# Fewer probability transposes per head, and a reordered hand-over between the last key job, the output-weight split and the late attention steps

A Trainium2 kernel in raw Bass, reviewed for correctness before it was run.

## The reference

~~~python
import jax
import jax.numpy as jnp
from jax import lax
import numpy as np
D_MODEL = 1024
BATCH = 1
SEQ = 512
DEPTH = 2
HEAD_DIM = 64
N_HEADS_A = 8
N_HEADS_B = 8
WIDTH_A = N_HEADS_A * HEAD_DIM
WIDTH_B = N_HEADS_B * HEAD_DIM
DILATED_CONFIGS = ((128, 1), (512, 4), (2048, 16))
SEG = 128
Q_BLOCK = 128
RET_HEADS = 4
RET_QK_DIM = D_MODEL // RET_HEADS
RET_V_DIM = 2 * D_MODEL // RET_HEADS
RET_CHUNK = 128
MLP_HIDDEN = 4 * D_MODEL
RMS_EPS = 1e-6
GN_EPS = 1e-6
EVEN_IN = 3 * WIDTH_A + 3 * WIDTH_B + N_HEADS_B
ODD_IN = 6 * D_MODEL
N_EVEN = (DEPTH + 1) // 2
N_ODD = DEPTH // 2
kernel_name = "hybrid_dilated_fox_retention_trunk"
def _rms_norm(x, g):
    xf = x.astype(jnp.float32)
    y = xf * lax.rsqrt(jnp.mean(xf * xf, axis=-1, keepdims=True) + RMS_EPS)
    return (y * g.astype(jnp.float32)).astype(x.dtype)
def _split_heads(t, n):
    b, s, _ = t.shape
    return t.reshape(b, s, n, -1).transpose(0, 2, 1, 3)
def _merge_heads(t):
    b, h, s, e = t.shape
    return t.transpose(0, 2, 1, 3).reshape(b, s, h * e)
def _alibi_slopes(n):
    return 2.0 ** (-8.0 * (jnp.arange(n, dtype=jnp.float32) + 1.0) / n)
def _retention_gammas(n):
    return 1.0 - 2.0 ** (-5.0 - jnp.arange(n, dtype=jnp.float32))
def _to_streams(t, dilation, padded_len):
    b, h, s, e = t.shape
    t = jnp.pad(t, ((0, 0), (0, 0), (0, padded_len - s), (0, 0)))
    t = t.reshape(b, h, padded_len // dilation, dilation, e)
    t = jnp.swapaxes(t, 2, 3)
    return t.reshape(b, h, dilation, padded_len // (dilation * SEG), SEG, e)
def _from_streams(t, s):
    b, h, d, n, _, e = t.shape
    t = t.reshape(b, h, d, n * SEG, e)
    t = jnp.swapaxes(t, 2, 3).reshape(b, h, d * n * SEG, e)
    return t[:, :, :s]
def _dilated_branch(q, k, v, slopes, window, dilation):
    b, h, s, dh = q.shape
    n_steps = window // dilation
    span = dilation * SEG
    padded = -(-s // span) * span
    qs = _to_streams(q, dilation, padded)
    ks = _to_streams(k, dilation, padded)
    vs = _to_streams(v, dilation, padded)
    n_blk = qs.shape[3]
    prev_pad = ((0, 0), (0, 0), (0, 0), (1, 0), (0, 0), (0, 0))
    kk = jnp.concatenate([jnp.pad(ks, prev_pad)[:, :, :, :-1], ks], axis=4)
    vv = jnp.concatenate([jnp.pad(vs, prev_pad)[:, :, :, :-1], vs], axis=4)
    scores = jnp.einsum("bhrnqe,bhrnke->bhrnqk", qs, kk,
                        preferred_element_type=jnp.float32) * (dh ** -0.5)
    qi = jnp.arange(SEG)[:, None]
    ki = jnp.arange(2 * SEG)[None, :]
    steps = qi + SEG - ki
    band = (steps >= 0) & (steps <= n_steps)
    has_prev = (jnp.arange(n_blk) > 0)[:, None, None] | (ki >= SEG)[None]
    valid = band[None] & has_prev
    dist = (steps * dilation).astype(jnp.float32)
    logits = scores - slopes[None, :, None, None, None, None] * dist
    logits = jnp.where(valid, logits, -jnp.inf)
    m = jnp.max(logits, axis=-1, keepdims=True)
    p = jnp.exp(logits - m)
    den = jnp.sum(p, axis=-1, keepdims=True)
    o = jnp.einsum("bhrnqk,bhrnke->bhrnqe", p, vv.astype(jnp.float32)) / den
    lse = m + jnp.log(den)
    return _from_streams(o, s), _from_streams(lse, s)[..., 0]
def _dilated_attention(q, k, v, slopes):
    outs, lses = [], []
    for window, dilation in DILATED_CONFIGS:
        o, l = _dilated_branch(q, k, v, slopes, window, dilation)
        outs.append(o)
        lses.append(l)
    w = jax.nn.softmax(jnp.stack(lses, axis=0), axis=0)
    return jnp.einsum("gbhs,gbhse->bhse", w, jnp.stack(outs, axis=0))
def _forgetting_attention(q, k, v, log_f):
    b, h, s, dh = q.shape
    c = jnp.cumsum(log_f, axis=-1)
    nb = s // Q_BLOCK
    qb = q.reshape(b, h, nb, Q_BLOCK, dh).transpose(2, 0, 1, 3, 4)
    cb = c.reshape(b, h, nb, Q_BLOCK).transpose(2, 0, 1, 3)
    kpos = jnp.arange(s)
    vf = v.astype(jnp.float32)
    def block(args):
        i, q_i, c_i = args
        sc = jnp.einsum("bhqe,bhke->bhqk", q_i, k,
                        preferred_element_type=jnp.float32) * (dh ** -0.5)
        sc = sc + c_i[..., None] - c[:, :, None, :]
        qpos = i * Q_BLOCK + jnp.arange(Q_BLOCK)
        sc = jnp.where(kpos[None, :] <= qpos[:, None], sc, -jnp.inf)
        p = jax.nn.softmax(sc, axis=-1)
        return jnp.einsum("bhqk,bhke->bhqe", p, vf)
    o = lax.map(block, (jnp.arange(nb), qb, cb))
    return o.transpose(1, 2, 0, 3, 4).reshape(b, h, s, dh)
def _retention(q, k, v, gammas):
    b, h, s, dk = q.shape
    dv = v.shape[-1]
    C = RET_CHUNK
    n = s // C
    q = q.astype(jnp.float32)
    k = k.astype(jnp.float32) * (dk ** -0.5)
    v = v.astype(jnp.float32)
    log_g = jnp.log(gammas)
    idx = jnp.arange(C, dtype=jnp.float32)
    rel = idx[:, None] - idx[None, :]
    decay_in = jnp.where(rel >= 0, jnp.exp(log_g[:, None, None] * jnp.maximum(rel, 0.0)), 0.0)
    q_dec = jnp.exp(log_g[:, None] * (idx + 1.0))[None, :, :, None]
    k_dec = jnp.exp(log_g[:, None] * (C - 1.0 - idx))[None, :, :, None]
    chunk_dec = jnp.exp(log_g * C)[None, :, None, None]
    def chunks(t):
        return t.reshape(b, h, n, C, t.shape[-1]).transpose(2, 0, 1, 3, 4)
    def step(state, inp):
        q_i, k_i, v_i = inp
        inner = jnp.einsum("bhqd,bhkd->bhqk", q_i, k_i) * decay_in
        o = (jnp.einsum("bhqk,bhkv->bhqv", inner, v_i)
             + jnp.einsum("bhqd,bhdv->bhqv", q_i, state) * q_dec)
        state = chunk_dec * state + jnp.einsum("bhkd,bhkv->bhdv", k_i * k_dec, v_i)
        return state, o
    state0 = jnp.zeros((b, h, dk, dv), jnp.float32)
    _, o = lax.scan(step, state0, (chunks(q), chunks(k), chunks(v)))
    return o.transpose(1, 2, 0, 3, 4).reshape(b, h, s, dv)
def _even_mixer(h, w_in, b_f, w_out, slopes):
    proj = h @ w_in
    cuts = [WIDTH_A, 2 * WIDTH_A, 3 * WIDTH_A,
            3 * WIDTH_A + WIDTH_B, 3 * WIDTH_A + 2 * WIDTH_B, 3 * WIDTH_A + 3 * WIDTH_B]
    qa, ka, va, qb, kb, vb, f_logit = jnp.split(proj, cuts, axis=-1)
    oa = _dilated_attention(_split_heads(qa, N_HEADS_A), _split_heads(ka, N_HEADS_A),
                            _split_heads(va, N_HEADS_A), slopes)
    log_f = jax.nn.log_sigmoid(f_logit.astype(jnp.float32) + b_f.astype(jnp.float32))
    ob = _forgetting_attention(_split_heads(qb, N_HEADS_B), _split_heads(kb, N_HEADS_B),
                               _split_heads(vb, N_HEADS_B), jnp.swapaxes(log_f, 1, 2))
    o = jnp.concatenate([_merge_heads(oa), _merge_heads(ob)], axis=-1).astype(h.dtype)
    return o @ w_out
def _odd_mixer(h, w_in, w_out, gammas):
    proj = h @ w_in
    q, k, v, g = jnp.split(proj, [D_MODEL, 2 * D_MODEL, 4 * D_MODEL], axis=-1)
    o = _retention(_split_heads(q, RET_HEADS), _split_heads(k, RET_HEADS),
                   _split_heads(v, RET_HEADS), gammas)
    mu = jnp.mean(o, axis=-1, keepdims=True)
    var = jnp.mean(jnp.square(o - mu), axis=-1, keepdims=True)
    o = _merge_heads((o - mu) * lax.rsqrt(var + GN_EPS))
    y = (jax.nn.silu(g.astype(jnp.float32)) * o).astype(h.dtype)
    return y @ w_out
def _squared_relu_mlp(h, w1, w2):
    return jnp.square(jax.nn.relu(h @ w1)) @ w2
def setup_inputs(seed: int = 0) -> dict:
    key = jax.random.key(seed)
    ks = jax.random.split(key, 12)
    f32 = jnp.float32
    out_scale = (2.0 * DEPTH) ** -0.5
    def dense(k, shape, fan_in, scale=1.0):
        return jax.random.normal(k, shape, f32) * (scale * fan_in ** -0.5)
    return {
        "x": jax.random.normal(ks[0], (BATCH, SEQ, D_MODEL), f32),
        "norm_mix_g": 1.0 + 0.02 * jax.random.normal(ks[1], (DEPTH, D_MODEL), f32),
        "norm_ffn_g": 1.0 + 0.02 * jax.random.normal(ks[2], (DEPTH, D_MODEL), f32),
        "even_w_in": dense(ks[3], (N_EVEN, D_MODEL, EVEN_IN), D_MODEL),
        "even_b_f": 2.0 + 0.5 * jax.random.normal(ks[4], (N_EVEN, N_HEADS_B), f32),
        "even_w_out": dense(ks[5], (N_EVEN, WIDTH_A + WIDTH_B, D_MODEL), WIDTH_A + WIDTH_B, out_scale),
        "odd_w_in": dense(ks[6], (N_ODD, D_MODEL, ODD_IN), D_MODEL),
        "odd_w_out": dense(ks[7], (N_ODD, 2 * D_MODEL, D_MODEL), 2 * D_MODEL, out_scale),
        "ffn_w_in": dense(ks[8], (DEPTH, D_MODEL, MLP_HIDDEN), D_MODEL),
        "ffn_w_out": dense(ks[9], (DEPTH, MLP_HIDDEN, D_MODEL), MLP_HIDDEN, out_scale),
        "final_g": 1.0 + 0.02 * jax.random.normal(ks[10], (D_MODEL,), f32),
    }
def reference(x, norm_mix_g, norm_ffn_g, even_w_in, even_b_f, even_w_out,
              odd_w_in, odd_w_out, ffn_w_in, ffn_w_out, final_g):
    slopes = _alibi_slopes(N_HEADS_A)
    gammas = _retention_gammas(RET_HEADS)
    for layer in range(DEPTH):
        h = _rms_norm(x, norm_mix_g[layer])
        if layer % 2 == 0:
            i = layer // 2
            x = x + _even_mixer(h, even_w_in[i], even_b_f[i], even_w_out[i], slopes)
        else:
            i = layer // 2
            x = x + _odd_mixer(h, odd_w_in[i], odd_w_out[i], gammas)
        h = _rms_norm(x, norm_ffn_g[layer])
        x = x + _squared_relu_mlp(h, ffn_w_in[layer], ffn_w_out[layer])
    return _rms_norm(x, final_g)
_drawn_inputs = setup_inputs
def setup_inputs(seed=0):
    import zlib
    import numpy as np
    out = dict(_drawn_inputs(seed))
    spreads = {}
    factors = {'norm_mix_g': 3.677, 'norm_ffn_g': 3.289, 'final_g': 2.927}
    for name, (base, spread) in spreads.items():
        noise = np.random.default_rng([zlib.crc32(name.encode()), seed]).standard_normal(out[name].shape)
        drawn = base * np.exp(spread * noise) if base else spread * noise
        out[name] = jnp.asarray(drawn.astype(out[name].dtype))
    for name, factor in factors.items():
        out[name] = (out[name] * factor).astype(out[name].dtype)
    return out
~~~

## The kernel before

This version passed the check below.

Parts that the change does not touch are left out, as marked.

~~~python
from contextlib import ExitStack
import numpy as np
import concourse.bass as bass
from concourse import mybir
F32 = mybir.dt.float32
F32R = mybir.dt.float32r
BF16 = mybir.dt.bfloat16
F16 = mybir.dt.float16
ALU = mybir.AluOpType
ACT = mybir.ActivationFunctionType
P = 128
S = 512
D = 1024
TT = S // P
KT = D // P
HD = 64
WA = 512
NHEAD = 16
NFOX = 8
RH = 4
HID = 4096
CHUNKS = HID // D
EPS = 1e-6
PASSES = ((0, 0), (0, 1), (1, 0))
NEG = -1e30
BIG = 3.0e38
PAN_O = 8
JOB_O = 4 * PAN_O + 1
DEV_O = 9
A11, A12, S1, S4, S2, S3, A22 = ("A11", "A12", "S1", "S4", "S2", "S3", "A22")
B11, B21, T1, B22, T2, T3, T4 = ("B11", "B21", "T1", "B22", "T2", "T3", "T4")
FIRST = ((A11, B11), (A12, B21), (S1, T1), (S4, B22), (S2, T2), (S3, T3), (A22, T4))
SECOND = ((A11, B11), (S1, T1), (A12, B21), (S4, B22), (S2, T2), (S3, T3), (A22, T4))
VALUES = (tuple(b for _, b in FIRST), tuple(b for _, b in SECOND))
PRODUCTS = ((0, True, (-1, 6), (-1, 2), (1, 0), False),
# ... lines 36 to 41 left out
W_SLOTS = 3
A_SLOTS = 3
PAIRS = ((0, 1), (2, 3))
SECTIONS = [("mlp", s) for s in range(2 * CHUNKS)]
# ... lines 46 to 48 left out
SECTION = {section: n for n, section in enumerate(SECTIONS)}
QK_ORDER = ((A11, B11, "X"), (A12, B21, "Z"), (S1, T1, "Y"), (S2, T2, "X"), (S4, B22, "Y"), (S3, T3, "X"), (A22, T4, "X"))
QK_VALUES = tuple(value for _, value, _ in QK_ORDER)
QK_LO_BASE = (0, 4, 9, 14, 19)
# ... lines 53 to 58 left out
USES = [(*section, v) for section in SECTIONS for v in values_of(*section)]
USE = {key: n for n, key in enumerate(USES)}
PRODUCT_KEYS = [(*section, v) for section in SECTIONS if section != ("qk", 0)
                for v in (QK_VALUES if section[0] == "qk" else values_of(*section))]
PRODUCT_COUNT = {key: n for n, key in enumerate(PRODUCT_KEYS)}
SUM_COUNT = {(section, v): 16 * n + 16 for v in (T1, T2, T3, T4)
             for n, section in enumerate(x for x in SECTIONS if x != ("qk", 0) and (x != ("qk", 2) or v in (T3, T4)))}
TILES = {}
# ... lines 67 to 79 left out
LANDED = {}
# ... lines 81 to 89 left out
MLP_END_ORDER = (2, 3, 0, 1)
HT_BASE = (0, 8, 14, 22)
# ... lines 92 to 122 left out
QK_LOAD = {B11: 0, "B12": 0, B21: 1, B22: 1}
# ... lines 124 to 127 left out
OUT_ADDS = (((0, 0), (1, 0), (1, 1), (0, 1), (4, 0), (4, 1), (3, 0), (5, 0), (3, 1), (5, 1), (2, 0), (2, 1), (6, 0), (6, 1)),
            ((0, 0), (1, 0), (1, 1), (0, 1), (2, 0), (2, 1), (4, 0), (3, 0), (4, 1), (3, 1), (5, 0), (5, 1), (6, 0), (6, 1)))
OUT_BEFORE = ((-1, 2), (-1, 5), (0, 0), (0, 4), (-1, 3), (0, 1), (-1, 6))
# ... lines 131 to 134 left out
FIRST_X, FIRST_Z, FIRST_Y = 2, 0, 4
OUT_BANK = (0, 2, 4, 2, 0, 0, 0)
def sums_of(norm):
    return {1: 0, 2: 4 * (CHUNKS + 1), 3: 4 * (CHUNKS + 2)}[norm]
E_PANELS = [("v", 0), ("qk", 0), ("qk", 1), ("qk", 2), ("v", 1), ("qk", 3), ("out", 0), ("out", 1)]
GATE_JOB = 4
GATE_COLS = 32 + NFOX
def e_bank(j):
    return j if j < 4 else j % 2
def e_first_job(n):
    return 4 * n + (1 if n >= 1 else 0)
def e_job_of(pair, which):
    panel = {0: 1, 1: 2, 2: 3, 3: 5}[pair // 2]
    return e_first_job(panel) + 2 * (pair % 2) + which
def e_lev(job):
    return e_aev(job) - (4 if job < e_first_job(4) else 8)
def e_aev(job):
    return job + 1 if job < GATE_JOB else job
STEPS = {7: [(0, None, None, None)],
# ... lines 154 to 159 left out
         14: [(7, 6, 5, None)],
         15: [(8, 7, 6, 2)],
         16: [(9, 8, 7, None)],
         17: [(10, 9, None, 3)],
         18: [(11, 10, None, None)],
         21: [(None, None, 8, None)],
         22: [(12, 11, 9, None)],
         23: [(13, 12, 10, 4)],
         24: [(14, 13, 11, None), (15, 14, 12, 5)]}
LAST_KEY = 24
TAIL = [(None, 15, 13, None), (None, None, 14, 6), (None, None, 15, None), (None, None, None, 7)]
OWN = (13, 15)
COPIED_PAIRS = 0
EARLY_KT = 6
WARM_UP = 9
P_SCALE = 2.0 ** 14
UNITS = ((3,), (2,), (1, 0))
ORDER = (3, 2, 1, 0)
OFF = {3: 0, 2: 512, 1: 896, 0: 1152}
UNIT_BLOCKS = (4, 3, 3)
UNIT_AT = (0, 8 * P, 14 * P)
POOL_PANELS = range(2, 7)
def same_parts_before(h):
    if h == 0 or h == 8 or h in OWN:
        return None
    return h - 1 if h < 8 else h - 2
def early_split(j):
    return j - 1 in STEPS and STEPS[j - 1][0][0] is not None and j < LAST_KEY
def landed_count(h):
    return OWN.index(h) + 1 if h in OWN else h + 1 - sum(own < h for own in OWN)
def value_count(j):
    return j if j < 4 else j - 13
def out_bank(j):
    return {27: 2, 28: 3}.get(j, j % 2)
def value_order(h):
    return (3, 2, 1, 0) if h % 2 else (0, 1, 2, 3)
def trunk(nc, x_in, norm_mix_g, norm_ffn_g, even_w_in, even_b_f, even_w_out, odd_w_in, odd_w_out,
# ... lines 197 to 205 left out
    with ExitStack() as ctx:
        def sb(name, shape, dt=F32):
            return ctx.enter_context(nc.sbuf_tensor(name, shape, dt))
        def sem(name):
            return ctx.enter_context(nc.semaphore(name))
# ... lines 211 to 260 left out
        ROWS = (slice(0, HD), slice(HD, P))
# ... lines 262 to 283 left out
        LOW, HIGH = slice(0, 256), slice(256, 512)
        H_BLOCK = {A11: 0, A12: 1, A22: 3, S1: 4, S4: 5, S2: 6, S3: 7}
# ... lines 286 to 330 left out
        QK_SUMS = {h: {"X": (2, 3), "Y": 0, "Z": 1} if h == 2 else {"X": (0, 1), "Y": 2, "Z": 3} for h in range(1, RH)}
# ... lines 332 to 342 left out
        ATT_OFF = (0, 512, 896, 1152)
        QK_BANK = (2, 3, 0, 1)
        oT = [arena_r[:, 0:8, :], arena_r[:, 8:16, :]]
        bank = [ctx.enter_context(nc.psum_tensor(f"bank{i}", [P, 512], F32)) for i in range(5)]
        pv = ctx.enter_context(nc.psum_tensor("pv", [P, 1024], F32))
        bank += [pv[:, 0:512], pv[:, 512:1024], ctx.enter_context(nc.psum_tensor("bank7", [P, 512], F32))]
        def parts_of(h):
            if h in OWN:
                return parts_own[OWN.index(h)]
            return parts_f if h >= 8 and h % 2 == 0 else parts_r
        def turned_of(h):
            return turned_own[OWN.index(h)] if h in OWN else turned_main
        def landed(h, u):
            return (p_own if h in OWN else p_landed)[u], 16 * landed_count(h)
        def hi_of(h, u):
            return parts_of(h)[:, UNIT_AT[u]:UNIT_AT[u] + P * UNIT_BLOCKS[u]]
        def lo_of(h, u):
            o = UNIT_AT[u] + P * UNIT_BLOCKS[u]
            return parts_of(h)[:, o:o + P * UNIT_BLOCKS[u]]
        raw_landed = [sem(f"raw_landed{c}") for c in range(4)]
        hi_split = sem("hi_split")
        lo_split = sem("lo_split")
        job_done = sem("job_done")
        aev = sem("aev")
        lev = sem("lev")
        last_key = sem("last_key")
# ... lines 369 to 405 left out
        gate_exp = sem("gate_exp")
        gate_ln = sem("gate_ln")
        negc_ready = sem("negc_ready")
        negc_saved = sem("negc_saved")
        table_tmp = sem("table_tmp")
        table_ready = sem("table_ready")
        bias_landed = [sem(f"bias_landed{i}") for i in range(2)]
        score_done = sem("score_done")
        logit_ready = sem("logit_ready")
        prob_ready = sem("prob_ready")
        p_hi = sem("p_hi")
        p_lo = sem("p_lo")
        p_landed = [sem(f"p_landed{u}") for u in range(3)]
        p_own = [sem(f"p_own{u}") for u in range(3)]
        key_copied = sem("key_copied")
        value_rest = sem("value_rest")
        value_mid = sem("value_mid")
        value_last = sem("value_last")
        o_summed = sem("o_summed")
        pv_done = sem("pv_done")
        rden_ready = sem("rden_ready")
        o_norm = sem("o_norm")
        oT_done = sem("oT_done")
        oT_hi = sem("oT_hi")
        oT_lo = sem("oT_lo")
        m_landed = [sem(f"m_landed{i}") for i in range(8)]
        m_hi = sem("m_hi")
# ... lines 433 to 482 left out
        def _(sp):
            def load_x(t):
                sp.dma_start(x[:, t, :], x_tiles[t]).then_inc(x_landed[t], 16)
            def quarter(n, c, srcs):
                if n == 0:
                    pass
                else:
                    sp.wait_ge(lo_split, 4 * n + c - 3)
                for e, src in enumerate(srcs):
                    dst = raw[:, c, e, :]
                    if len(src.shape) == 3:
                        dst = dst.rearrange("p (w n) -> p w n", w=2)
                    sp.dma_start(dst, src).then_inc(raw_landed[c], 16)
            def plain(w, r0, c0):
                return [w[bass.ds(r0 + P * k, P), bass.ds(c0, 512)] for k in range(KT)]
# ... lines 498 to 500 left out
            def panel(n, srcs):
                for c in range(4):
                    quarter(n, c, srcs[2 * c:2 * c + 2])
            def e_panel(n):
                kind, i = E_PANELS[n]
                if kind == "v":
                    return plain(w_even, 0, 3 * WA * i + 2 * WA)
# ... lines 508 to 510 left out
            load_x(0)
            first = e_panel(0)
            quarter(0, 0, first[0:2])
            quarter(0, 1, first[2:4])
            load_x(1)
            for c in range(2, 4):
                quarter(0, c, first[2 * c:2 * c + 2])
            load_x(2)
            load_x(3)
            with nc.allow_non_contiguous_dma(reason="eight biases, one a partition"):
                for dst, src in ((causal[:, :], c_causal), (delta, c_delta), (lncount, c_lncount),
                                 (bias_f[:, :], even_b_f.rearrange("a f -> f a"))):
                    sp.dma_start(dst, src).then_inc(const_landed, 16)
            sp.dma_start(wf[:, :, :], w_even[:, 6 * WA:6 * WA + NFOX].rearrange("(k p) n -> p k n", p=P)
                         ).then_inc(wf_landed, 16)
            def turn_parts(h):
                for u in range(3):
                    sp.wait_ge(p_lo, 3 * h + u + 1)
                    if u == 0 and h:
                        sp.wait_ge(pv_done, {13: 12, 14: 13, 15: 14}.get(h, h))
                    o, n = UNIT_AT[u], 2 * UNIT_BLOCKS[u]
                    sp.dma_start_transpose(turned_of(h)[:, o:o + P * n].rearrange("p (k n) -> p k n", n=P),
                                           parts_of(h)[:, o:o + P * n]).then_inc(landed(h, u)[0], 16)
            def copy_keys(pair):
                sp.wait_ge(aev, e_aev(e_job_of(pair, 1)))
                for head, own in enumerate(ROWS):
                    sp.dma_start(k_stack[ROWS[1 - head], pair % 2, head, :].bitcast(F32),
                                 k_stack[own, pair % 2, head, :].bitcast(F32)).then_inc(key_copied, 16)
            def turn_next(steps):
                for h, g, v, _ in steps:
                    if (h, g) == (1, 0):
                        turn_parts(0)
                    if v is not None and v + 1 < NHEAD:
                        turn_parts(v + 1)
            panel(1, e_panel(1))
            panel(2, e_panel(2))
            for n in range(1, 6):
                for q in range(4):
                    j = e_first_job(n) + q
                    quarter(n + 2, q, e_panel(n + 2)[2 * q:2 * q + 2])
                    if E_PANELS[n][0] == "qk" and q % 2 and 2 * E_PANELS[n][1] + q // 2 < COPIED_PAIRS:
                        copy_keys(2 * E_PANELS[n][1] + q // 2)
                    turn_next(STEPS.get(j, []))
            turn_next(TAIL)
            sp.wait_ge(pv_done, NHEAD)
            for t in range(TT):
                load_x(t)
            def split_done(key, half):
                sp.wait_ge(m_lo, split_count(*key, half))
            def added_by(section, values, half):
                for value in values:
                    sp.wait_ge(t_made[value][half], SUM_COUNT[section, value])
            def tile_free(key, half):
                kind, n, part = key
                if (kind, n) == ("mlp", 0):
                    tile = load_tile(key)
                    if tile < 2:
                        sp.wait_ge(lo_split, 4 * (PAN_O - 1) + 2 * tile + half + 1)
                    else:
                        sp.wait_ge(job_done, JOB_O - 4)
                    return
                before = SECTIONS[SECTION[kind, n] - 1]
# ... lines 573 to 586 left out
            def block_in(key):
# ... lines 588 to 590 left out
                for half in range(2):
# ... lines 592 to 608 left out
                    src = w[r0 + 256 * half:r0 + 256 * half + 256, c0:c0 + 512].rearrange("(k p) n -> p k n", p=P)
                    sp.dma_start(dst, src).then_inc(m_landed[2 * tile + half], 16)
            for section in SECTIONS:
                for part in loads_of(*section):
                    block_in((*section, part))
            for t in range(2):
                sp.wait_ge(xn_ready, 16 + 2 * t + 1)
                sp.dma_start(out_tiles[token_tile(4, t)], xn_end[:, t, :]).then_inc(out_saved[t], 16)
            sp.wait_ge(tile_scaled, 1)
            sp.dma_start(out_tiles[token_tile(4, 2)][:, 512:D], xn_last[:, 0, 512:D]).then_inc(out_saved[0], 16)
            sp.wait_ge(first_done, 1)
            sp.dma_start(out_tiles[token_tile(4, 2)][:, 0:512], xn_last[:, 0, 0:512]).then_inc(out_saved[0], 16)
            sp.wait_ge(first_done, 2)
            sp.dma_start(out_tiles[token_tile(4, TT - 1)][:, 0:512], xn_last[:, 1, 0:512]).then_inc(out_saved[1], 16)
            sp.wait_ge(out_saved[0], 16 * 3)
            sp.wait_ge(out_saved[1], 16 * 3)
        @block.tensor
        def _(pe):
# ... lines 627 to 642 left out
            def first_stage(g, i):
# ... lines 644 to 647 left out
                if g % CHUNKS == 0:
                    if op in (S1, S4, S2, S3):
                        pe.wait_ge(hs_lo, 4 * (norm - 1) + (S1, S4, S2, S3).index(op) + 1)
                    else:
                        pe.wait_ge(hT_lo, ht_count(norm, *{A11: (1, 0), A12: (1, 1), A22: (3, 1)}[op]))
# ... lines 653 to 756 left out
                mm = pe.transpose(bank[2 + k // 4][:, P * (k % 4):P * (k % 4) + P],
                                  gain_cols[:, k:k + 1].to_broadcast([P, P]), ident[:, :])
                if k % 4 == 3:
                    mm.then_inc(gain_spread, 1)
            keep_busy(3)
            def scores_unit(h, u):
                q = 3 * h + u
                ready = ((4 * h - 1), 4 * h, 4 * h + 1)[u]
                if ready > 0:
                    pe.wait_ge(logit_ready, ready)
                if u == 0:
                    pe.wait_ge(lev, e_lev(e_job_of(h // 2, 1)) + (h == NHEAD - 1))
                    if h // 2 < COPIED_PAIRS:
                        pe.wait_ge(key_copied, 32 * (h // 2 + 1))
                dst = bank[2 + q % 2]
                col = 0
                head, st = h % 2, (h // 2) % 2
                if h == 0 and u == 0:
                    pe.wait_ge(k_zeros, 4)
                for tb in UNITS[u]:
                    n = P * (tb + 1)
                    tokens = slice(P * tb, P * tb + P)
                    pe.matmul(dst[:, col:col + n], q_stack[:, st, head, tokens], k_stack[:, st, head, 0:n],
                              start=True, stop=False)
                    mm = pe.matmul(dst[:, col:col + n], q_stack[:, st, head, tokens], k_lo[st][:, head, 0:n],
                                   start=False, stop=True)
                    col += n
                mm.then_inc(score_done, 1)
            def gather_values(h):
# ... lines 786 to 788 left out
                for u in range(3):
                    pe.wait_ge(*landed(h, u))
                    block = UNIT_AT[u]
                    for tb in UNITS[u]:
                        for s in range(tb + 1):
                            hi = turned_of(h)[:, block:block + P]
                            lo = turned_of(h)[:, block + P * UNIT_BLOCKS[u]:block + P * UNIT_BLOCKS[u] + P]
                            block += P
                            pe.matmul(pv[:, 256 * tb:256 * tb + 3 * HD], hi, v_parts[:, s, h % 8, :],
# ... lines 798 to 821 left out
            def e_job_free(j):
# ... lines 823 to 829 left out
                elif p < 25:
                    pe.wait_ge(lev, e_lev(p) + (p == LAST_KEY))
                else:
                    pe.wait_ge(dev, 1 + p - 24)
# ... lines 834 to 864 left out
            def project(j, k, stat, mov):
                if k == 0:
                    e_job_free(j)
                for i, (a, b) in enumerate(PASSES):
                    mm = pe.matmul(bank[e_bank(j)][:, :], stat(k, a), mov(k, b), start=(k == 0 and i == 0),
                                   stop=(k == KT - 1 and i == 2))
# ... lines 871 to 882 left out
            def k_tile(j, k):
# ... lines 884 to 890 left out
                    out_part(j, [k])
                    return
                if q == 0 and k % 2 == 0:
                    pe.wait_ge(lo_split, 4 * n + k // 2 + 1)
                if E_PANELS[n][0] == "v":
                    project(j, k, lambda k, a: hT[a][:, k, P * q:P * q + P], lambda k, b: panel_part(w, b, k))
                else:
                    c = 256 * (q % 2) + P * (q // 2)
                    project(j, k, lambda k, a: panel_part(w, a, k)[:, c:c + P], lambda k, b: hT[b][:, k, :])
            def attention(h, g, v, pair, n):
                if n == (0 if h == 14 else 1) and v is not None:
                    gather_values(v)
                if n in (0, 3, 6) and h is not None:
                    scores_unit(h, n // 3)
                if n == 5 and pair is not None:
                    turn_output(pair)
            def beside(steps, jobs_k):
                pieces = 10 * len(steps)
                for i, (j, k) in enumerate(jobs_k):
                    k_tile(j, k)
                    for n in range(i * pieces // len(jobs_k), (i + 1) * pieces // len(jobs_k)):
                        attention(*steps[n // 10], n % 10)
            for j in range(GATE_JOB + 1, 25):
                beside(STEPS.get(j - 1, []), [(j, k) for k in range(KT)])
            last = STEPS[24]
            beside(last[0:1], [(25, 0), (25, 1), (25, 2), (25, 3)])
# ... lines 917 to 933 left out
            def qk_part(h, q, part, tokens, waits):
                use = USE["qk", h, part]
                first = QK_BANK[q]
                for k in range(4):
                    if waits:
                        w_ready(use, k)
                    for i, (a, b) in enumerate(PASSES):
                        stat = w_slots[use_slot(use)][:, a, k, P * q:P * q + P]
                        if tokens is None:
                            mov, dst = h_ops[:, part:part + 3:2, b, k, :], bank[first][:, :].rearrange("p (t n) -> p t n", t=2)
                        else:
# ... lines 945 to 1015 left out
            def value_gate(h, i, tiles=range(2)):
# ... lines 1017 to 1019 left out
                if h == 0 and op in (S1, S4, S2, S3):
                    pe.wait_ge(hs_lo, 4 + (S1, S4, S2, S3).index(op) + 1)
                for b in tiles:
                    if i == 0 and h == 0:
# ... lines 1024 to 1072 left out
            TURNS = {(0, 0, 0): 3, (0, 0, 6): 2, (0, 1, 3): 1, (1, 0, 2): 0}
# ... lines 1074 to 1134 left out
        def _(act):
            def split(n, c, slot, first_job=None):
                if first_job is not None:
                    act.wait_ge(job_done, first_job)
# ... lines 1139 to 1208 left out
            def h_sum_hi(norm, op):
                act.wait_ge(s_made, sums_of(norm) + (S1, S2, S4, S3).index(op) + 1)
                nc.scalar.activation(h_ops[:, H_BLOCK[op], 0], a_source("odd" if norm in (2, 3) else 0, op),
                                     ACT.Copy).then_inc(hs_hi, 1)
# ... lines 1213 to 1276 left out
            def operand_hi(g, i):
# ... lines 1278 to 1284 left out
                else:
                    act.wait_ge(s_made, sums_of(2 * (g // CHUNKS) + 1) + 4 * (g % CHUNKS + 1) + (S1, S2, S4, S3).index(op) + 1)
                nc.scalar.activation(a_ring[a_slot(g, i)][:, 0], a_source(1, op), ACT.Copy).then_inc(a_hi, 1)
            def mlp(g):
# ... lines 1289 to 1422 left out
            def parts_hi(g, u):
                act.wait_ge(prob_ready, 4 * g + (1, 2, 4)[u])
                if same_parts_before(g) is not None:
                    act.wait_ge(*landed(same_parts_before(g), u))
                o, n = OFF[UNITS[u][0]], P * UNIT_BLOCKS[u]
                nc.scalar.activation(hi_of(g, u), prob[:, g % 2, o:o + n], ACT.Copy, scale=P_SCALE).then_inc(p_hi, 1)
            def step(h, g, v, pair, next_split=None):
# ... lines 1430 to 1440 left out
                if h is not None:
                    exps(h, UNITS[2])
            def split_for(j):
                n = (j - 1) // 4 if j > GATE_JOB else 0
                q = j - e_first_job(n)
                split(n + 1, q, n % 2, e_first_job(n) if q == 0 else None)
            def value_second(j):
                q = value_count(j) % 4
# ... lines 1449 to 1451 left out
            for n, (kind, i) in enumerate(E_PANELS):
                for q in range(4):
                    j = e_first_job(n) + q
                    if j == LAST_KEY or early_split(j):
                        pass
                    elif n < 7:
                        split_for(j)
                    elif q < 2:
                        w_hi(0, 0, q)
                    if kind == "v" and q or n in (1, 5) and q == 0:
                        value_second(3 if n == 1 else j - 1)
                    if kind == "v":
# ... lines 1464 to 1468 left out
                        nc.scalar.activation(v_parts[:, q, :, HD:2 * HD], bank[e_bank(j)][:, :].rearrange("p (h n) -> p h n", h=NFOX),
                                             ACT.Copy).then_inc(aev, 1)
                    if kind == "qk":
                        pair, which = 2 * i + q // 2, q % 2
                        act.wait_ge(job_done, j + 1)
                        if pair >= 2:
                            act.wait_ge(score_done, 6 * (pair - 1))
                        st, src = pair % 2, bank[j % 2]
                        for head, own in enumerate(ROWS):
                            if which == 0:
                                last = nc.scalar.activation(q_stack[own, st, head, :], src[own, :], ACT.Copy,
                                                            scale=HD ** -0.5)
                            else:
                                for rows in ROWS if pair >= COPIED_PAIRS else (own,):
                                    last = nc.scalar.activation(k_stack[rows, st, head, :], src[own, :], ACT.Copy)
                                if j == LAST_KEY and head == 0:
                                    last.then_inc(last_key, 1)
                        last.then_inc(aev, 1)
                        if j == LAST_KEY:
                            split(n + 1, q, n % 2)
                    for st in STEPS.get(j, []):
                        step(*st, j + 1 if early_split(j + 1) else None)
                if n == 0:
                    act.wait_ge(job_done, GATE_JOB + 1)
                    nc.scalar.activation(gate[:, 2, :], bank[GATE_JOB % 2][32:GATE_COLS, :], ACT.Copy
                                         ).then_inc(gate_low, 1)
                    act.wait_ge(gate_abs, 1)
                    nc.scalar.activation(gate[:, 2, :], gate[:, 1, :], ACT.Exp, scale=-1.0).then_inc(gate_exp, 1)
                    act.wait_ge(gate_exp, 1)
                    nc.scalar.activation(gate[:, 1, :], gate[:, 2, :], ACT.Ln, bias=1.0).then_inc(gate_ln, 1)
                if n == 5:
                    for st in TAIL:
                        step(*st)
            norm_tiles(1)
            for g in range(CHUNKS):
# ... lines 1504 to 1549 left out
            def out_operand_hi(p, i):
# ... lines 1551 to 1561 left out
                else:
                    act.wait_ge(os_made, 4 * p + (S1, S2, S4, S3).index(op) + 1)
                nc.scalar.activation(out_ring[i % 3][0], a_source("out", op), ACT.Copy).then_inc(oa_hi, 1)
            def third_part_hi():
# ... lines 1566 to 1693 left out
        def _(dve):
            def split(n, c, slot):
                dve.wait_ge(hi_split, 4 * n + c + 1)
                nc.vector.tensor_tensor(panel_quarter(slot, 1, c), raw[:, c], panel_quarter(slot, 0, c).bitcast(F32),
# ... lines 1698 to 1829 left out
            def logits(h, u):
# ... lines 1831 to 1835 left out
                if h >= 2:
                    dve.wait_ge(p_lo, 3 * (h - 2) + u + 1)
                dve.wait_ge(score_done, 3 * h + u + 1)
                col = 0
# ... lines 1840 to 1852 left out
            def parts_lo(g, u):
                dve.wait_ge(p_hi, 3 * g + u + 1)
                o, n = OFF[UNITS[u][0]], P * UNIT_BLOCKS[u]
                nc.vector.scalar_tensor_tensor(out=lo_of(g, u), in0=prob[:, g % 2, o:o + n], scalar=P_SCALE, in1=hi_of(g, u),
                                               op0=ALU.mult, op1=ALU.subtract).then_inc(p_lo, 1)
            def value_sum(h):
                pair = h // 2
# ... lines 1860 to 1878 left out
            def output_lo(pair):
                dve.wait_ge(oT_hi, pair + 1)
                nc.vector.scalar_tensor_tensor(out=oT[1][:, pair, :], in0=bank[7][:, :], scalar=P_SCALE ** -1,
                                               in1=oT[0][:, pair, :].bitcast(F32), op0=ALU.mult,
                                               op1=ALU.subtract).then_inc(oT_lo, 1)
            def key_lo(j, head):
                st, src = (2 * E_PANELS[5][1] + (j - e_first_job(5)) // 2) % 2, bank[j % 2]
                own = ROWS[head]
                done = nc.vector.tensor_tensor(k_lo[st][own, head, :], src[own, :], k_stack[own, st, head, :].bitcast(F32),
                                               ALU.subtract)
                done.then_inc(lev, 1)
            def step(h, g, v, pair):
                if h is not None:
                    logits(h, 0)
                if g is not None:
                    for u in range(3):
                        parts_lo(g, u)
                if v is not None:
                    value_sum(v)
                if h is not None:
                    logits(h, 1)
                    logits(h, 2)
                if pair is not None:
                    output_lo(pair)
            def value_rest_of(j):
                c = value_count(j)
                dve.wait_ge(aev, e_aev(j))
                if c == 4:
                    dve.wait_ge(oT_done, 3)
                elif c:
                    dve.wait_ge(value_last, c)
                nc.vector.tensor_tensor(v_rest[c // 4].rearrange("p (h n) -> p h n", h=NFOX),
                                        bank[e_bank(j)][:, :].rearrange("p (h n) -> p h n", h=NFOX),
                                        v_parts[:, c % 4, :, HD:2 * HD], ALU.subtract).then_inc(value_rest, 1)
            for n, (kind, i) in enumerate(E_PANELS):
                for q in range(4):
                    j = e_first_job(n) + q
                    if j == LAST_KEY:
                        dve.wait_ge(last_key, 1)
                        key_lo(j, 0)
                        dve.wait_ge(aev, e_aev(j))
                        key_lo(j, 1)
                        for st in STEPS[j]:
                            step(*st)
                        continue
                    if kind != "out" and n + 1 not in POOL_PANELS:
                        split(n + 1, q, n % 2)
                    if kind == "v":
                        value_rest_of(j)
                    if kind == "qk":
                        pair, which = 2 * i + q // 2, q % 2
                        dve.wait_ge(aev, e_aev(j))
                        st, src = pair % 2, bank[j % 2]
                        for head, own in enumerate(ROWS):
                            if which == 0:
                                last = nc.vector.scalar_tensor_tensor(
                                    out=q_stack[ROWS[1 - head], st, head, :], in0=src[own, :], scalar=HD ** -0.5,
                                    in1=q_stack[own, st, head, :].bitcast(F32), op0=ALU.mult, op1=ALU.subtract)
                            else:
                                last = nc.vector.tensor_tensor(k_lo[st][own, head, :], src[own, :],
                                                               k_stack[own, st, head, :].bitcast(F32), ALU.subtract)
                        last.then_inc(lev, 1)
                    if kind == "out":
# ... lines 1942 to 1944 left out
                        if n < 7:
                            if q == 0:
                                dve.wait_ge(lo_split, 4 * 7)
                            split(n + 1, q, n % 2)
                        elif q < 2:
                            w_lo(0, 0, q)
# ... lines 1951 to 1996 left out
            def h_sum_lo(norm, op):
                dve.wait_ge(hs_hi, 4 * (norm - 1) + (S1, S4, S2, S3).index(op) + 1)
                nc.vector.tensor_tensor(h_ops[:, H_BLOCK[op], 1], a_source("odd" if norm in (2, 3) else 0, op),
                                        h_ops[:, H_BLOCK[op], 0].bitcast(F32), ALU.subtract).then_inc(hs_lo, 1)
# ... lines 2001 to 2490 left out
        def _(pool):
# ... lines 2492 to 2508 left out
            for n, (st, head) in enumerate(((0, 0), (0, 1), (1, 0), (1, 1))):
                nc.gpsimd.memset(k_lo[st][ROWS[1 - head], head, :].bitcast(F32), 0.0).then_inc(k_zeros, 1)
                pool.wait_ge(k_zeros, n + 1)
            def value_third(c):
# ... lines 2513 to 2515 left out
            def bias_table(h):
# ... lines 2517 to 2525 left out
                nc.gpsimd.tensor_tensor(table[:, h % 2, :], table[:, h % 2, :], lncount,
                                        ALU.add).then_inc(table_ready, 1)
            def split_lo(n, c):
                pool.wait_ge(hi_split, 4 * n + c + 1)
                pool.wait_ge(lo_split, 4 * n + c)
                nc.gpsimd.tensor_tensor(panel_quarter((n + 1) % 2, 1, c), raw[:, c],
                                        panel_quarter((n + 1) % 2, 0, c).bitcast(F32), ALU.subtract).then_inc(lo_split, 1)
            def mask(h, tb, dst=None):
                own = table[:, h % 2, P * tb:P * tb + P]
                nc.gpsimd.tensor_tensor(own if dst is None else dst, own, causal[:, :], ALU.add).then_inc(mask_made, 1)
            def first_masks(h):
                pool.wait_ge(bias_landed[h % 2], 16 * ((h - 8) // 2 + 1))
# ... lines 2538 to 2577 left out
            bias_table(8)
            split_lo(4, 2)
            normalise(2)
            first_masks(8)
            bias_table(9)
            later_masks(8)
            split_lo(4, 3)
            first_masks(9)
            bias_table(10)
            later_masks(9)
            split_lo(5, 0)
            normalise(3)
            first_masks(10)
            bias_table(11)
            later_masks(10)
            split_lo(5, 1)
            value_third(4)
            first_masks(11)
            bias_table(12)
            later_masks(11)
            split_lo(5, 2)
            value_third(5)
            bias_table(13)
            first_masks(12)
            split_lo(5, 3)
            value_third(6)
            split_lo(6, 0)
            value_third(7)
            split_lo(6, 1)
            later_masks(12)
            split_lo(6, 2)
            first_masks(13)
            bias_table(14)
            normalise(4)
            later_masks(13)
            first_masks(14)
            bias_table(15)
            split_lo(6, 3)
            later_masks(14)
            normalise(5)
            first_masks(15)
            later_masks(15)
            normalise(6)
            pool.wait_ge(score_done, 3 * NHEAD)
            load_gain(1)
            def add_tile(value, half, dst, src):
                part = slice(1024 * half, 1024 * half + 1024)
                pool.dma_start(raws[dst][:, part], raws[src][:, part], accum_op=ALU.add).then_inc(t_made[value][half], 16)
            def add_columns(n, value, half, dst, src):
                (to, to_cols), (of, of_cols) = qk_source(n, dst), qk_source(n, src)
                k = slice(2 * half, 2 * half + 2)
                to, of = (raws[tile].rearrange("p (k n) -> p k n", k=4)[:, k, cols] for tile, cols in ((to, to_cols), (of, of_cols)))
                pool.dma_start(to, of, accum_op=ALU.add).then_inc(t_made[value][half], 16)
            def qk_weight_sum(n, value):
                for half in range(2):
# ... lines 2633 to 2724 left out
_INS = ["x", "norm_mix_g", "norm_ffn_g", "even_w_in", "even_b_f", "even_w_out", "odd_w_in", "odd_w_out",
# ... lines 2726 to 2740 left out
def kernel(**inputs):
# ... lines 2742 to 2745 left out
    for name, a in [(n, inputs[n]) for n in _INS] + list(constants().items()):
        a = np.ascontiguousarray(a)
        arrays[f"in_{name}"] = a
        args.append(nc.dram_tensor(f"in_{name}", a.shape, mybir.dt.from_np(a.dtype), kind="ExternalInput").ap())
    args.append(nc.dram_tensor("out_0", (1, S, D), F32, kind="ExternalOutput").ap())
    negc_dram = nc.dram_tensor("negc_dram", (NFOX, S), F32, kind="Internal").ap()
# ... lines 2752 to 2755 left out
~~~

## The change

The change shortens the even mixer's attention phase. Each head's probability parts are turned with two DMA transposes instead of three, the second covering the adjacent units 1 and 2. Around the last key projection, the low part of the odd head's key, the split of the last quarter of the first output-weight panel and the load of the next panel's last quarter all move later, so that they do not hold up the logits of heads 14 and 15. Head 12's score matmuls are issued later within their projection job, and the unused key-copy path is removed.

~~~diff
--- before.py
+++ after.py
@@ -168,9 +168,8 @@
          24: [(14, 13, 11, None), (15, 14, 12, 5)]}
 LAST_KEY = 24
 TAIL = [(None, 15, 13, None), (None, None, 14, 6), (None, None, 15, None), (None, None, None, 7)]
 OWN = (13, 15)
-COPIED_PAIRS = 0
 EARLY_KT = 6
 WARM_UP = 9
 P_SCALE = 2.0 ** 14
 UNITS = ((3,), (2,), (1, 0))
@@ -178,8 +177,10 @@
 OFF = {3: 0, 2: 512, 1: 896, 0: 1152}
 UNIT_BLOCKS = (4, 3, 3)
 UNIT_AT = (0, 8 * P, 14 * P)
 POOL_PANELS = range(2, 7)
+TURNS = ((0,), (1, 2))
+TURN_OF = {u: d for d, units in enumerate(TURNS) for u in units}
 def same_parts_before(h):
     if h == 0 or h == 8 or h in OWN:
         return None
     return h - 1 if h < 8 else h - 2
@@ -352,9 +353,9 @@
             return parts_f if h >= 8 and h % 2 == 0 else parts_r
         def turned_of(h):
             return turned_own[OWN.index(h)] if h in OWN else turned_main
         def landed(h, u):
-            return (p_own if h in OWN else p_landed)[u], 16 * landed_count(h)
+            return (p_own if h in OWN else p_landed)[TURN_OF[u]], 16 * landed_count(h)
         def hi_of(h, u):
             return parts_of(h)[:, UNIT_AT[u]:UNIT_AT[u] + P * UNIT_BLOCKS[u]]
         def lo_of(h, u):
             o = UNIT_AT[u] + P * UNIT_BLOCKS[u]
@@ -414,11 +415,10 @@
         logit_ready = sem("logit_ready")
         prob_ready = sem("prob_ready")
         p_hi = sem("p_hi")
         p_lo = sem("p_lo")
-        p_landed = [sem(f"p_landed{u}") for u in range(3)]
-        p_own = [sem(f"p_own{u}") for u in range(3)]
-        key_copied = sem("key_copied")
+        p_landed = [sem(f"p_landed{d}") for d in range(len(TURNS))]
+        p_own = [sem(f"p_own{d}") for d in range(len(TURNS))]
         value_rest = sem("value_rest")
         value_mid = sem("value_mid")
         value_last = sem("value_last")
         o_summed = sem("o_summed")
@@ -523,20 +523,15 @@
                     sp.dma_start(dst, src).then_inc(const_landed, 16)
             sp.dma_start(wf[:, :, :], w_even[:, 6 * WA:6 * WA + NFOX].rearrange("(k p) n -> p k n", p=P)
                          ).then_inc(wf_landed, 16)
             def turn_parts(h):
-                for u in range(3):
-                    sp.wait_ge(p_lo, 3 * h + u + 1)
-                    if u == 0 and h:
+                for units in TURNS:
+                    sp.wait_ge(p_lo, 3 * h + units[-1] + 1)
+                    if units[0] == 0 and h:
                         sp.wait_ge(pv_done, {13: 12, 14: 13, 15: 14}.get(h, h))
-                    o, n = UNIT_AT[u], 2 * UNIT_BLOCKS[u]
+                    o, n = UNIT_AT[units[0]], 2 * sum(UNIT_BLOCKS[u] for u in units)
                     sp.dma_start_transpose(turned_of(h)[:, o:o + P * n].rearrange("p (k n) -> p k n", n=P),
-                                           parts_of(h)[:, o:o + P * n]).then_inc(landed(h, u)[0], 16)
-            def copy_keys(pair):
-                sp.wait_ge(aev, e_aev(e_job_of(pair, 1)))
-                for head, own in enumerate(ROWS):
-                    sp.dma_start(k_stack[ROWS[1 - head], pair % 2, head, :].bitcast(F32),
-                                 k_stack[own, pair % 2, head, :].bitcast(F32)).then_inc(key_copied, 16)
+                                           parts_of(h)[:, o:o + P * n]).then_inc(landed(h, units[0])[0], 16)
             def turn_next(steps):
                 for h, g, v, _ in steps:
                     if (h, g) == (1, 0):
                         turn_parts(0)
@@ -546,13 +541,13 @@
             panel(2, e_panel(2))
             for n in range(1, 6):
                 for q in range(4):
                     j = e_first_job(n) + q
-                    quarter(n + 2, q, e_panel(n + 2)[2 * q:2 * q + 2])
-                    if E_PANELS[n][0] == "qk" and q % 2 and 2 * E_PANELS[n][1] + q // 2 < COPIED_PAIRS:
-                        copy_keys(2 * E_PANELS[n][1] + q // 2)
+                    if j != LAST_KEY:
+                        quarter(n + 2, q, e_panel(n + 2)[2 * q:2 * q + 2])
                     turn_next(STEPS.get(j, []))
             turn_next(TAIL)
+            quarter(7, 3, e_panel(7)[6:8])
             sp.wait_ge(pv_done, NHEAD)
             for t in range(TT):
                 load_x(t)
             def split_done(key, half):
@@ -765,10 +760,8 @@
                 if ready > 0:
                     pe.wait_ge(logit_ready, ready)
                 if u == 0:
                     pe.wait_ge(lev, e_lev(e_job_of(h // 2, 1)) + (h == NHEAD - 1))
-                    if h // 2 < COPIED_PAIRS:
-                        pe.wait_ge(key_copied, 32 * (h // 2 + 1))
                 dst = bank[2 + q % 2]
                 col = 0
                 head, st = h % 2, (h // 2) % 2
                 if h == 0 and u == 0:
@@ -899,10 +892,11 @@
                     project(j, k, lambda k, a: panel_part(w, a, k)[:, c:c + P], lambda k, b: hT[b][:, k, :])
             def attention(h, g, v, pair, n):
                 if n == (0 if h == 14 else 1) and v is not None:
                     gather_values(v)
-                if n in (0, 3, 6) and h is not None:
-                    scores_unit(h, n // 3)
+                at = (4, 6, 8) if h == 12 else (0, 3, 6)
+                if n in at and h is not None:
+                    scores_unit(h, at.index(n))
                 if n == 5 and pair is not None:
                     turn_output(pair)
             def beside(steps, jobs_k):
                 pieces = 10 * len(steps)
@@ -1478,17 +1472,17 @@
                             if which == 0:
                                 last = nc.scalar.activation(q_stack[own, st, head, :], src[own, :], ACT.Copy,
                                                             scale=HD ** -0.5)
                             else:
-                                for rows in ROWS if pair >= COPIED_PAIRS else (own,):
+                                for rows in ROWS:
                                     last = nc.scalar.activation(k_stack[rows, st, head, :], src[own, :], ACT.Copy)
                                 if j == LAST_KEY and head == 0:
                                     last.then_inc(last_key, 1)
                         last.then_inc(aev, 1)
-                        if j == LAST_KEY:
-                            split(n + 1, q, n % 2)
                     for st in STEPS.get(j, []):
                         step(*st, j + 1 if early_split(j + 1) else None)
+                    if j == LAST_KEY:
+                        split_for(j)
                 if n == 0:
                     act.wait_ge(job_done, GATE_JOB + 1)
                     nc.scalar.activation(gate[:, 2, :], bank[GATE_JOB % 2][32:GATE_COLS, :], ACT.Copy
                                          ).then_inc(gate_low, 1)
@@ -1889,8 +1883,11 @@
                 done.then_inc(lev, 1)
             def step(h, g, v, pair):
                 if h is not None:
                     logits(h, 0)
+                if h == 14:
+                    dve.wait_ge(aev, e_aev(LAST_KEY))
+                    key_lo(LAST_KEY, 1)
                 if g is not None:
                     for u in range(3):
                         parts_lo(g, u)
                 if v is not None:
@@ -1915,10 +1912,8 @@
                     j = e_first_job(n) + q
                     if j == LAST_KEY:
                         dve.wait_ge(last_key, 1)
                         key_lo(j, 0)
-                        dve.wait_ge(aev, e_aev(j))
-                        key_lo(j, 1)
                         for st in STEPS[j]:
                             step(*st)
                         continue
                     if kind != "out" and n + 1 not in POOL_PANELS:
@@ -2611,13 +2606,13 @@
             normalise(4)
             later_masks(13)
             first_masks(14)
             bias_table(15)
-            split_lo(6, 3)
             later_masks(14)
             normalise(5)
             first_masks(15)
             later_masks(15)
+            split_lo(6, 3)
             normalise(6)
             pool.wait_ge(score_done, 3 * NHEAD)
             load_gain(1)
             def add_tile(value, half, dst, src):
~~~

## The check

The check is the build for the chip, then a run in the instruction-level simulator with its race detector on. The run must end, and the outputs must be finite and agree with the reference within bounds. The ways it can end:

A. it passes
B. a data race: two accesses to the same memory (SBUF, PSUM or DRAM) that nothing orders, a PSUM bank conflict among them
C. a semaphore race: a wait that different increments can meet, or an increment or clear that is not ordered with a wait and can change what the wait sees
D. deadlock or hang: instructions wait on each other for ever, whether the build finds the cycle, the simulator stops, or the run times out
E. NaN or inf turns up in an output or on the way
F. wrong values: finite, but they differ from the reference by more than the check allows
G. a read of memory that was never written or still holds another tile's data, or an access out of bounds
H. the build refuses the kernel: no space, an operand or instruction that the hardware rules do not allow, or a check of the builder such as low-precision accumulation
I. the chip stops the program with an error

## The review, before the run

**Merged transpose.** `UNIT_AT = (0, 8P, 14P)` and `UNIT_BLOCKS = (4, 3, 3)` put unit 1 at 8P–14P and unit 2 at 14P–20P, hi then lo.
- The second DMA has `o = 8P` and `n = 2*(3+3) = 12`, so it covers exactly 8P–20P in `parts_of(h)` and `turned_of(h)`. Block positions are unchanged for `gather_values`.
- It waits `p_lo >= 3h+3`, which covers both units; the hi writes follow through DVE's `p_hi` wait.
- Each semaphore still gains 16 per head, so `16 * landed_count(h)` stays right. `TURN_OF` maps units 0, 1, 2 to 0, 1, 1.
- The `pv_done` wait still precedes both DMAs of a head, so reuse of `turned_main` and increment order hold.
- `parts_hi(g, 1)` now also waits for unit 2 of an earlier head. That head's parts were made in an earlier step, so there is no cycle.
- All transposes stay on SP.

**Name `TURNS`.** The tensor block has its own `TURNS = {(0, 0, 0): 3, ...}`. It is local to `def _(pe)`. The new global is used only at module level, in `trunk` and in SP's `turn_parts`. `landed` uses `TURN_OF`. No clash.

**Key low part, `key_lo(24, 1)`.** It now follows `logits(14, 0)`.
- `scores_unit(14, ·)` needs `lev >= e_lev(24) = 16`, given by `key_lo(24, 0)`. Head 15 needs 17.
- `logits(14, 0)` needs head 14's scores and not head 15's, so there is no circle through `lev`.
- Bank 0 is rewritten by job 26, whose bank-free wait is `e_lev(p) + (p == LAST_KEY)` = 17. Job 25 uses bank 1 and depends on job 23.
- The ACT reads of bank 0 and writes of `k_stack` are covered by `dve.wait_ge(aev, e_aev(LAST_KEY))`.
- `step` runs with `h == 14` once, so `lev` gets both increments.

**Split of panel 6, quarter 3.** `split_for(24)` gives n = 5, q = 3, hence `split(6, 3, 1, None)`, as before, now after the steps of heads 14 and 15.
- Those steps need Pool's masks for 14 and 15. `split_lo(6, 3)`, which waits `hi_split >= 28`, moved behind `later_masks(15)`. Left in its old place it would have deadlocked.
- `normalise(6)` still follows; it belongs to TAIL.
- The order of `hi_split` and `lo_split` increments is unchanged. DVE's wait on `4 * 7` belongs to panel 6, after the last-key steps.
- PE needs this quarter only for k = 6, 7, which also need output pairs 6 and 7 from TAIL; `EARLY_KT = 6` agrees.

**Load of panel 7, quarter 3.** It still waits `lo_split >= 28`, so both readers of `raw[:, 3]` are finished. It is skipped at j = 24 and issued once after `turn_next(TAIL)`. Its consumer is ACT's split at n = 6, after ACT's TAIL. SP's TAIL turns heads 14 and 15 and needs nothing from panel 7. The `raw_landed[3]` counts are unchanged.

**Head 12 scores at pieces 4, 6, 8.** With 8 k-tiles, piece 4 falls after `k_tile(23, 3)` and piece 8 after `k_tile(23, 7)`; all three units are issued before job 24. `gather_values(9)` now precedes them. It needs `turn_parts(9)`, from SP's j = 21 work, and head 8's sum, neither of which depends on head 12. Banks 2 and 3 keep their `logit_ready` waits. Job 24's bank needs job 22's `lev`, which comes before DVE's step for head 12.

**Removed path.** With `COPIED_PAIRS = 0` every removed branch was dead, and ACT keeps `for rows in ROWS`. Arithmetic is unchanged, so numerics are not at risk.

**Least trust.** The late `lo_split` 28: an unseen PE wait on the whole of panel 6 before head 15's scores would hang. The output jobs' k order argues against it. A lesser doubt is a builder limit on a 12-block transpose; 8 and 6 blocks were accepted.

Chances: A 88%, B 3%, C 1%, D 4%, E 0.5%, F 1%, G 0.5%, H 1.5%, I 0.5%.

Forecast: A

## The result

The version passed the check. It also gave the right result on a Trainium2 chip.

## An earlier try

An earlier version of this change deadlocked:

~~~text
DeadlockException: Deadlock detected!
simulate(): machine quiescent with 45 timeline(s) still parked — deadlock:
  core 0 I-12453: parked on SemWait { wait: SyncWait { sync_type: semaphore, id: 162, ant_name: Some("p_hi"), wait_mode: sem_ge_imm, wait_value: Some(43), wait_reg: None }, receive_overhead_ns: 7 }
  core 0 I-12455: parked on DeviceAcquire { device: Engine { engine: DVE, component: WAIT_STAGE }, role: OTHER, parts: DeviceParts { mask: 65535, mode: 0 } }
  core 0 I-12457: parked on DeviceAcquire { device: Engine { engine: DVE, component: WAIT_STAGE }, role: OTHER, parts: DeviceParts { mask: 65535, mode: 0 } }
  core 0 I-12459: parked on DeviceAcquire { device: Engine { engine: DVE, component: WAIT_STAGE }, role: OTHER, parts: DeviceParts { mask: 65535, mode: 0 } }
  core 0 I-14849: parked on SemWait { wait: SyncWait { sync_type: semaphore, id: 160, ant_name: Some("logit_ready"), wait_mode: sem_ge_imm, wait_value: Some(62), wait_reg: None }, receive_overhead_ns: 35 }
  core 0 I-14851: parked on DeviceAcquire { device: Engine { engine: Pool, component: WAIT_STAGE }, role: OTHER, parts: DeviceParts { mask: 65535, mode: 0 } }
[cut]
~~~

From that version to this one:

~~~diff
--- before.py
+++ after.py
@@ -536,21 +536,23 @@
                     if (h, g) == (1, 0):
                         turn_parts(0)
                     if v is not None and v + 1 < NHEAD:
                         turn_parts(v + 1)
             panel(1, e_panel(1))
             panel(2, e_panel(2))
             for n in range(1, 6):
                 for q in range(4):
                     j = e_first_job(n) + q
-                    quarter(n + 2, q, e_panel(n + 2)[2 * q:2 * q + 2])
+                    if j != LAST_KEY:
+                        quarter(n + 2, q, e_panel(n + 2)[2 * q:2 * q + 2])
                     turn_next(STEPS.get(j, []))
             turn_next(TAIL)
+            quarter(7, 3, e_panel(7)[6:8])
             sp.wait_ge(pv_done, NHEAD)
             for t in range(TT):
                 load_x(t)
             def split_done(key, half):
                 sp.wait_ge(m_lo, split_count(*key, half))
             def added_by(section, values, half):
                 for value in values:
                     sp.wait_ge(t_made[value][half], SUM_COUNT[section, value])
             def tile_free(key, half):
~~~

## Which parts matter

Each of these was run through the same check:

- the change without its part at lines 356 to 420 (from `return (p_own if h in OWN else p_landed)[u], 16 * landed_count(h)`) of the kernel before: deadlocked ("DeadlockException: Deadlock detected! / simulate(): machine quiescent with 51 timeline(s) still parked — deadlock: /   core 0 I-12114: parked on SemWait { wait: SyncWait { sync_type: semaphore, id: 162, ant_name: Some("p_hi"), wait_mode: sem_ge_imm, wait_value: Some(6), wait_reg: None }, receive_overhead_ns: 7 }")
- the change without its part at lines 1487 to 1893 (from `if j == LAST_KEY:`) of the kernel before: deadlocked ("DeadlockException: Deadlock detected! / simulate(): machine quiescent with 23 timeline(s) still parked — deadlock: /   core 0 I-12448: parked on SemWait { wait: SyncWait { sync_type: semaphore, id: 159, ant_name: Some("score_done"), wait_mode: sem_ge_imm, wait_value: Some(46), wait_reg: None }, receive_overhead_ns: 11 }")

## Why

**The earlier try decides the riskiest place.** It differed in one part: SP still called `quarter(7, 3, ...)` at job 24, ahead of `turn_next(STEPS[24])`.

- That load runs `sp.wait_ge(lo_split, 4 * n + c - 3)`, which is 4·7+3−3 = 28.
- Increment 28 comes from Pool's `split_lo(6, 3)`, which waits `hi_split >= 28`. ACT gives that in `split_for(j)`, now placed after all of `STEPS[24]`.
- The second entry of `STEPS[24]`, `(15, 14, 12, 5)`, contains the parts of head 14. `parts_hi(14, 0)` waits on `landed(12, 0)`, because `same_parts_before(14)` is 12.
- `turn_parts(12)` comes from v = 11, the first entry of `STEPS[24]`. In SP's code it stands behind the load that was waiting.

So SP waited for Pool, Pool for ACT (at `hi_split` 28, or before it through DVE's logits of head 15), and ACT for SP. The printed `p_hi` wait of 43 is `parts_lo(14, 0)`, since 3·14+0+1 = 43, in DVE's second step of job 24. The `logit_ready` wait of 62 fits: `logits(15, 1)` comes after that `parts_lo` in DVE's code. The log does not name that waiter's engine; the next line, an instruction held at Pool's wait stage, suggests Pool. ACT's own parked wait is not printed.

This version skips the load at `LAST_KEY` and issues it after `turn_next(TAIL)`. By then SP has issued every `turn_parts`, so ACT can leave its steps and raise `hi_split` to 28. ACT uses the data at n = 6, after its own TAIL.

**The two-transpose count.** Units 1 and 2 are adjacent, at 8P–14P and 14P–20P, so one DMA of 12 blocks covers them. The wait on `3 * h + units[-1] + 1` covers both low parts.

The semaphores must follow. Without the `TURN_OF` part, SP increments `p_landed[0]` and `p_landed[1]` but not `p_landed[2]`, on which consumers still wait. That run deadlocked with DVE at `p_hi` 6. This is `parts_lo(1, 2)`, held by `parts_hi(1, 2)`, which waits for head 0's unit 2.

**The moved `key_lo`.** Up to job 24 there are sixteen key and query jobs, and the last one contributes two `lev` increments. So `key_lo(24, 0)` gives 16 and `key_lo(24, 1)` gives 17.

Head 14's scores need 16; head 15's need `e_lev(...) + (h == NHEAD - 1)` = 17. The new call stands after `logits(14, 0)`, which needs `lev` only at 16, and before anything of head 15 in DVE's code. The wait `dve.wait_ge(aev, e_aev(LAST_KEY))` orders it behind ACT's `k_stack` writes.

The run without lines 1487 to 1893 removes this call while the old one stays deleted. It stopped at `score_done` 46, which is `logits(15, 0)`, because `lev` never reaches 17. That run also put ACT's split back in its old place, so it says nothing about that move alone.

**Pool's order.** `split_lo(6, 3)` had to move behind `later_masks(15)`. In its old place, before `later_masks(14)`, it would wait for `hi_split` 28, which ACT gives only after head 14's later logits. Those logits would need the masks behind it. This is read from the code with the mask routines left out, and was not run.

**Head 12's scores.** Pieces 4, 6 and 8 all fall inside job 23, behind `gather_values(9)`. Head 9's parts and turn do not depend on head 12. The pass covers this; a version without it was not run.

**Not settled.** Whether any single move is needed for speed is not shown. The bodies of `normalise` and the mask routines are left out, so their waits are inferred.

## On a chip

The version also gave the right result on a Trainium2 chip; timings which that run did not meet remain open. The Trainium skill's DMA page says that two transposing streams in flight at once can silently corrupt both outputs; in the printed code, every DMA transpose is issued from SP, so that hazard does not arise there. That one chip run covers all timings is shown by nothing.

## The review in hindsight

The forecast was right. The deciding step was tying the late `lo_split` 28 to its consumers and finding that the load of panel 7's last quarter now follows `turn_next(TAIL)`. The review also put its least trust on that semaphore, on which, by the code, SP stood in the earlier try.

One gap remains. The review said the load "is skipped at j = 24 and issued once after `turn_next(TAIL)`" and checked its readers, but never asked what the old place would have done. SP's own code order answers that: the load stood before `turn_parts(12)`, which `parts_hi(14, 0)` needs. The review's remaining doubt was an unseen PE wait; the circle that the earlier try met ran through SP. It did see the matching circle for Pool's `split_lo(6, 3)`.

It counted `lev` as 16 and 17 and the transpose semaphores as 0, 1, 1. The two runs with a part left out fit both counts.

## What to carry to other kernels

When a producer step is moved later on one engine, list every wait on its semaphore and look at what stands behind each waiter in that engine's code; a load queue that also issues transposes can close a circle. When several DMAs with a semaphore each are merged into one, the consumers' waits must be remapped in the same change, or a wait is left on a semaphore that nothing increments. When an increment moves from one routine to another, recount the total against the highest wait.
